# A change to a kernel

A Trainium2 kernel in Tile. Each change is traced through the code before it is run; then its result is given, and at the end why.

## The inputs

From the reference program:

~~~python
D_MODEL = 1024
BATCH = 1
SEQ = 256
DEPTH = 1
HEAD_DIM = 64
MOBA_HEADS = 8
MOBA_WIDTH = MOBA_HEADS * HEAD_DIM
MOBA_BLOCK = 256
MOBA_TOPK = 3
MOBA_Q_CHUNK = 16
DIFF_HEADS = 4
DIFF_QK_DIM = HEAD_DIM
DIFF_V_DIM = 2 * HEAD_DIM
DIFF_WIDTH = DIFF_HEADS * DIFF_V_DIM
MIX_WIDTH = MOBA_WIDTH + DIFF_WIDTH
IN_SPLITS = (MOBA_WIDTH, MOBA_WIDTH, MOBA_WIDTH,
             DIFF_HEADS * 2 * DIFF_QK_DIM, DIFF_HEADS * 2 * DIFF_QK_DIM, DIFF_WIDTH)
IN_COLS = sum(IN_SPLITS)
ATTN_Q_BLOCK = 128
ROPE_THETA = 10000.0
EPS = 1e-6
NEG_INF = -1e30
PEER_HEADS = 8
PEER_NKEYS = 128
PEER_EXPERTS = PEER_NKEYS * PEER_NKEYS
PEER_DK = 256
PEER_HALF = PEER_DK // 2
PEER_TOPK = 16
PEER_TOK_CHUNK = 128
kernel_name = "hymba_moba_diffattn_peer_layer"
_drawn_inputs = setup_inputs
def setup_inputs(seed: int = 0) -> dict:
    key = jax.random.key(seed)
    ks = jax.random.split(key, 20)
    f32 = jnp.float32
    def nrm(k, shape, scale):
        return jax.random.normal(k, shape, f32) * scale
    def gain(k, shape):
        return 1.0 + 0.01 * jax.random.normal(k, shape, f32)
    L = DEPTH
    return {
        "x": jax.random.normal(ks[0], (BATCH, SEQ, D_MODEL), f32),
        "attn_norm": gain(ks[1], (L, D_MODEL)),
        "w_in": nrm(ks[2], (L, D_MODEL, IN_COLS), D_MODEL ** -0.5),
        "q_norm_moba": gain(ks[3], (L, HEAD_DIM)),
        "k_norm_moba": gain(ks[4], (L, HEAD_DIM)),
        "q_norm_diff": gain(ks[5], (L, 2, DIFF_QK_DIM)),
        "k_norm_diff": gain(ks[6], (L, 2, DIFF_QK_DIM)),
        "lambda_q1": nrm(ks[7], (L, DIFF_QK_DIM), 0.1),
        "lambda_k1": nrm(ks[8], (L, DIFF_QK_DIM), 0.1),
        "lambda_q2": nrm(ks[9], (L, DIFF_QK_DIM), 0.1),
        "lambda_k2": nrm(ks[10], (L, DIFF_QK_DIM), 0.1),
        "moba_out_gain": gain(ks[11], (L, MOBA_HEADS, HEAD_DIM)),
        "diff_out_gain": gain(ks[12], (L, DIFF_HEADS, DIFF_V_DIM)),
        "w_out": nrm(ks[13], (L, MIX_WIDTH, D_MODEL), MIX_WIDTH ** -0.5),
        "ffn_norm": gain(ks[14], (L, D_MODEL)),
        "peer_query": nrm(ks[15], (L, D_MODEL, PEER_HEADS * PEER_DK), D_MODEL ** -0.5),
        "peer_sub_keys": nrm(ks[16], (L, PEER_HEADS, 2, PEER_NKEYS, PEER_HALF), PEER_HALF ** -0.5),
        "peer_down": nrm(ks[17], (L, PEER_EXPERTS, D_MODEL), D_MODEL ** -0.5),
        "peer_up": nrm(ks[18], (L, PEER_EXPERTS, D_MODEL), (PEER_HEADS * PEER_TOPK) ** -0.5),
    }
def setup_inputs(seed=0):
    import zlib
    import numpy as np
    out = dict(_drawn_inputs(seed))
    spreads = {}
    factors = {'attn_norm': 4.422,
     'q_norm_moba': 8.0,
     'k_norm_moba': 8.0,
     'q_norm_diff': 8.0,
     'k_norm_diff': 8.0,
     'lambda_k1': 29.152,
     'lambda_q2': 26.11,
     'lambda_k2': 38.515,
     'moba_out_gain': 50.525,
     'diff_out_gain': 64.0,
     'ffn_norm': 64.0,
     'lambda_q1': 8.0}
    for name, (base, spread) in spreads.items():
        noise = np.random.default_rng([zlib.crc32(name.encode()), seed]).standard_normal(out[name].shape)
        drawn = base * np.exp(spread * noise) if base else spread * noise
        out[name] = __import__('jax').numpy.asarray(drawn.astype(out[name].dtype))
    for name, factor in factors.items():
        out[name] = (out[name] * factor).astype(out[name].dtype)
    return out
~~~

## The kernel

This version passes the check below.

~~~python
import math
from contextlib import ExitStack
import numpy as np
import concourse.bass as bass
import concourse.tile as tile
from concourse import mybir
from concourse._compat import with_exitstack
FT = mybir.dt.float32
BF = mybir.dt.bfloat16
I32 = mybir.dt.int32
U32 = mybir.dt.uint32
AF = mybir.ActivationFunctionType
OP = mybir.AluOpType
AX = mybir.AxisListType
PSUM = bass.MemoryType.PSUM
P = 128
T = 256
NT = 2
D = 1024
KC = D // P
HD = 64
EPS = 1e-6
NKEY = 128
TOPK = 16
PH = 8
NSEL = PH * TOPK
NEG = -1e30
LAM0 = 0.8 - 0.6 * math.exp(-0.3 * 0)
PAIRS = [(a, b) for a in range(TOPK) for b in range(TOPK) if (a + 1) * (b + 1) <= TOPK]
NCAND = len(PAIRS)
RUNS = ((0, 1, 0, 8), (1, 1, 0, 4), (2, 1, 0, 2), (3, 1, 0, 2), (4, 4, 0, 1),
        (0, 1, 8, 8), (1, 1, 4, 4), (2, 1, 2, 3), (3, 1, 2, 2), (4, 1, 1, 2), (5, 3, 1, 1), (8, 8, 0, 1))
NHALF = 20
SEGS = ((0, 1, 16), (1, 1, 8), (2, 1, 5), (3, 1, 4), (4, 1, 3), (5, 1, 2), (6, 1, 2), (7, 1, 2), (8, 8, 1))
GT = 96
ST = T - GT
RING = 2
RING2 = 2
TRING = 7
JA = 36
WRING = 7
H_R, S_R = (3, 4, 6, 6, 6, 6, 5), 2
N_ACT = 2
OH = 2
@with_exitstack
def hymba_peer_kernel(ctx, tc, xT_d, x_d, an_d, fn_d, fnT_d, win_d, qkg_d, lam_d, og_d, wout_d,
                      wq_d, sk_d, uv_d, dn_d, rope_d, iop_d, outa_d, outb_d):
    nc = tc.nc
    V, S, G, PE = nc.vector, nc.scalar, nc.gpsimd, nc.tensor
    ctx.enter_context(tc.manual_schedule())
    left, right = ExitStack(), ExitStack()
    const = ctx.enter_context(tc.tile_pool(name="const", bufs=1))
    small = ctx.enter_context(tc.tile_pool(name="small", bufs=3))
    psA = ctx.enter_context(tc.tile_pool(name="psA", bufs=5, space=PSUM))
    psP = ExitStack()
    psB = psP.enter_context(tc.tile_pool(name="psB", bufs=3, space=PSUM))
    wts = left.enter_context(tc.tile_pool(name="wts", bufs=WRING))
    gat = ctx.enter_context(tc.tile_pool(name="gat", bufs=RING, side="right"))
    att = right.enter_context(tc.tile_pool(name="att", bufs=1, side="right"))
    aw = right.enter_context(tc.tile_pool(name="aw", bufs=2, side="right"))
    pj = ExitStack()
    pa = pj.enter_context(tc.tile_pool(name="pa", bufs=1, side="right"))
    pw = pj.enter_context(tc.tile_pool(name="pw", bufs=2, side="right"))
    def bcast(dst, src, n):
        nc.sync.dma_start(dst, bass.AP(tensor=src.tensor, offset=src.offset, ap=[[0, P], [1, n]]))
    def load_w(src, between=None):
        hs = []
        for hf in range(2):
            w = wts.tile([P, KC // 2, 512], FT, name="w")
            nc.sync.dma_start(w, src[:, hf * 4:hf * 4 + 4])
            hs.append(w)
            if between and hf == 0:
                between()
        return lambda k: hs[k // 4][:, k % 4]
    def ps():
        return psA.tile([P, 512], FT, name="psA")
    xT = [pa.tile([P, KC, P], FT, name=f"xT{t}") for t in range(NT)]
    x2 = [(att if t else const).tile([P, D], FT, name=f"x{t}") for t in range(NT)]
    an = pa.tile([P, KC], FT, name="an")
    nc.sync.dma_start(xT[0][:, :4], xT_d[0][:, :4])
    nc.scalar.dma_start(an, an_d)
    fnT = const.tile([P, KC], FT, name="fnT")
    rope = pa.tile([P, NT, 2, HD], FT, name="rope")
    qkg = pa.tile([P, 2, 6, HD], FT, name="qkg")
    lamt = pa.tile([P, 4, HD], FT, name="lamt")
    og = att.tile([P, D], FT, name="og")
    fn = att.tile([P, D], FT, name="fn")
    ij = pa.tile([P, P], I32, name="ij")
    G.iota(ij, pattern=[[1, P]], base=0, channel_multiplier=-1)
    ident = const.tile([P, P], FT, name="ident")
    V.tensor_scalar(ident, ij, 0.0, None, op0=OP.is_equal)
    identb = att.tile([P, P], BF, name="identb")
    V.tensor_scalar(identb, ij, 0.0, None, op0=OP.is_equal)
    maskb = att.tile([P, P], BF, name="maskb")
    V.tensor_scalar(maskb, ij, 0.0, NEG, op0=OP.is_gt, op1=OP.mult)
    iota = const.tile([P, NKEY], FT, name="iota")
    G.iota(iota, pattern=[[1, NKEY]], base=0, channel_multiplier=0, allow_small_or_imprecise_dtypes=True)
    def rsqrt(dst, ssq, n, mean):
        v = small.tile([P, n], FT, name="rs_v")
        a = small.tile([P, n], FT, name="rs_a")
        V.tensor_scalar(v, ssq, 1.0 / mean, EPS, op0=OP.mult, op1=OP.add)
        V.tensor_scalar(dst.bitcast(I32), v.bitcast(I32), 1, None, op0=OP.arith_shift_right)
        V.tensor_scalar(dst.bitcast(I32), dst.bitcast(I32), -1, 0x5F3759DF, op0=OP.mult, op1=OP.add)
        for _ in range(3):
            V.tensor_tensor(a, dst, v, op=OP.mult)
            V.scalar_tensor_tensor(a, a, -0.5, dst, op0=OP.mult, op1=OP.mult)
            V.scalar_tensor_tensor(dst, a, 1.5, dst, op0=OP.add, op1=OP.mult)
    def bc(t, n):
        return t[:, :, None].to_broadcast([P, t.shape[1], n])
    r1 = []
    def norm_in(tt):
        junk = aw.tile([P, D], FT, name="junk", tag="ex")
        ss = small.tile([P, 1], FT, name="ss1")
        for h in range(2):
            c = slice(4 * h, 4 * h + 4)
            V.tensor_tensor(xT[tt][:, c], xT[tt][:, c], an[:, c, None].to_broadcast([P, 4, P]), op=OP.mult)
        S.activation(junk, x2[tt], AF.Square, accum_out=ss)
        r = att.tile([P, 1], FT, name=f"r1_{tt}")
        rsqrt(r, ss, 1, D)
        r1.append(r)
    ropeC, ropeS = [], []
    def tables():
        for tt in range(NT):
            c = pa.tile([P, 6, HD], FT, name=f"rC{tt}")
            s = pa.tile([P, 6, HD], FT, name=f"rS{tt}")
            G.tensor_tensor(c, qkg[:, 0], rope[:, tt, 0, None, :].to_broadcast([P, 6, HD]), op=OP.mult)
            G.tensor_tensor(s, qkg[:, 1], rope[:, tt, 1, None, :].to_broadcast([P, 6, HD]), op=OP.mult)
            ropeC.append(c)
            ropeS.append(s)
    nlam = att.tile([P, 1], FT, name="nlam")
    def lambdas():
        le = pa.tile([P, 2], FT, name="le")
        lj = pa.tile([P, HD], FT, name="lj")
        for m in range(2):
            V.scalar_tensor_tensor(lj, lamt[:, 2 * m], 1.0, lamt[:, 2 * m + 1], op0=OP.mult, op1=OP.mult,
                                   accum_out=le[:, m:m + 1])
        S.activation(le, le, AF.Exp)
        V.tensor_tensor(nlam, le[:, 1:2], le[:, 0:1], op=OP.subtract)
        V.tensor_scalar(nlam, nlam, -LAM0, None, op0=OP.add)
        V.tensor_scalar(og[:, 512:], og[:, 512:], 1.0 - LAM0, None, op0=OP.mult)
    scale = HD ** -0.5
    DIFF, MOBA = 0, 1
    GRP = {0: (2, 2), 1: (4, 2), 2: (0, 1), 3: (1, 1)}
    W, qk, vals, pend, soft, outs, mixT = {}, {}, {}, {}, {}, {}, {}
    def proj(ci, tt):
        if ci not in W:
            W[ci] = load_w(win_d[ci])
        p = psB.tile([P, 512], FT, name="psB")
        for k in range(KC):
            PE.matmul(p, lhsT=xT[tt][:, k], rhs=W[ci](k), start=(k == 0), stop=(k == KC - 1))
        if ci >= 4:
            v = att.tile([P, 512], FT, name=f"v{ci}_{tt}")
            S.activation(v, p, AF.Copy, scale=r1[tt])
            vals[ci - 4, tt] = v
            return
        pr = pw.tile([P, 8, HD], FT, name="pr")
        S.activation(pr.rearrange("p h d -> p (h d)"), p, AF.Copy, scale=r1[tt])
        sq = aw.tile([P, 8, HD], FT, name="sq")
        S.activation(sq.rearrange("p h d -> p (h d)"), p, AF.Square, scale=r1[tt])
        ss = small.tile([P, 8], FT, name="ssq")
        V.tensor_reduce(ss, sq, axis=AX.X, op=OP.add)
        rs = small.tile([P, 8], FT, name="rsq")
        rsqrt(rs, ss, 8, HD)
        g0, n = GRP[ci]
        nh = 8 // n
        o = aw.tile([P, 8, HD], FT, name="qo")
        t = pw.tile([P, 8, HD], FT, name="qt")
        prv, ov, tv = (a.rearrange("p (h m) d -> p h m d", m=n) for a in (pr, o, t))
        for m in range(n):
            for hf in range(2):
                a = slice(hf * 32, hf * 32 + 32)
                b = slice(32 - hf * 32, 64 - hf * 32)
                G.tensor_tensor(tv[:, :, m, a], prv[:, :, m, b],
                                ropeS[tt][:, None, g0 + m, a].to_broadcast([P, nh, 32]), op=OP.mult)
            V.tensor_tensor(ov[:, :, m], prv[:, :, m],
                            ropeC[tt][:, None, g0 + m, :].to_broadcast([P, nh, HD]), op=OP.mult)
        G.tensor_tensor(o, o, t, op=OP.add)
        V.tensor_tensor(o, o, bc(rs, HD), op=OP.mult)
        pend[ci, tt] = o
    def turn(ci, tt):
        of = pend.pop((ci, tt)).rearrange("p h d -> p (h d)")
        pt = ps().rearrange("p (a b) -> p a b", b=P)
        for b in range(4):
            PE.transpose(pt[:, b], of[:, b * P:(b + 1) * P], ident)
        q = att.tile([P, 4, P], FT, name=f"qk{ci}_{tt}" if ci % 2 else f"qk{ci}")
        S.copy(q, pt)
        qk[ci, tt] = q
    def scores(tt, grp):
        cq = 2 * grp
        qT = qk[cq, tt]
        nk = (tt + 1) * P
        hb = 512 // nk
        ex = aw.tile([P, 8, nk], FT, name="ex")
        mx = small.tile([P, 8], FT, name="mx")
        z = small.tile([P, 8], FT, name="z")
        for b0 in range(0, 8, 2 * hb):
            pss = [ps().rearrange("p (a b) -> p a b", b=nk) for _ in range(2)]
            for j in range(hb):
                for par in range(2):
                    hd = b0 + 2 * j + par
                    p = pss[par]
                    rows = slice(64 * par, 64 * par + 64)
                    if tt:
                        PE.matmul(p[:, j, :P], lhsT=qT[rows, hd // 2], rhs=qk[cq + 1, 0][rows, hd // 2],
                                  start=True, stop=True)
                    PE.matmul(p[:, j, tt * P:], lhsT=identb, rhs=maskb, start=True, stop=False)
                    PE.matmul(p[:, j, tt * P:], lhsT=qT[rows, hd // 2], rhs=qk[cq + 1, tt][rows, hd // 2],
                              start=False, stop=True)
            for par in range(2):
                m = mx[:, b0 + par:b0 + 2 * hb:2]
                V.tensor_reduce(m, pss[par], axis=AX.X, op=OP.max)
                V.tensor_scalar(m, m, -scale, None, op0=OP.mult)
                for j in range(hb):
                    hd = b0 + 2 * j + par
                    S.activation(ex[:, hd], pss[par][:, j], AF.Exp, scale=scale, bias=mx[:, hd:hd + 1],
                                 accum_out=z[:, hd:hd + 1])
        rz = small.tile([P, 8], FT, name="rz")
        V.reciprocal(rz, z)
        if grp == DIFF:
            cf = small.tile([P, 4], FT, name="cf")
            rzv = rz.rearrange("p (h m) -> p h m", m=2)
            V.tensor_scalar(cf, rzv[:, :, 1], nlam, None, op0=OP.mult)
            for h in range(4):
                V.tensor_scalar(ex[:, 2 * h], ex[:, 2 * h], rz[:, 2 * h:2 * h + 1], None, op0=OP.mult)
                V.scalar_tensor_tensor(ex[:, 2 * h], ex[:, 2 * h + 1], cf[:, h:h + 1], ex[:, 2 * h],
                                       op0=OP.mult, op1=OP.add)
        soft[tt, grp] = ex, rz
    def probsT(tt, grp):
        ex, rz = soft.pop((tt, grp))
        nm, step = (4, 2) if grp == DIFF else (8, 1)
        nb = tt + 1
        blocks = [(h, kb) for h in range(nm) for kb in range(nb)]
        pT = att.tile([P, nm * nb, P], FT, name="pT", tag="pT")
        for i0 in range(0, len(blocks), 4):
            pt = ps().rearrange("p (a b) -> p a b", b=P)
            for j, (h, kb) in enumerate(blocks[i0:i0 + 4]):
                PE.transpose(pt[:, j], ex[:, h * step, kb * P:(kb + 1) * P], ident)
            S.copy(pT[:, i0:i0 + 4], pt)
        soft[tt, grp] = pT, rz
    def attend(tt, grp):
        pT, rz = soft.pop((tt, grp))
        nm, dv = (4, 128) if grp == DIFF else (8, 64)
        nb = tt + 1
        po = ps().rearrange("p (a b) -> p a b", b=dv)
        for h in range(nm):
            for kb in range(nb):
                PE.matmul(po[:, h], lhsT=pT[:, h * nb + kb],
                          rhs=vals[grp, kb][:, h * dv:(h + 1) * dv], start=(kb == 0), stop=(kb == nb - 1))
        o = aw.tile([P, nm, dv], FT, name="ao", tag="qo")
        sq = aw.tile([P, nm, dv], FT, name="sq")
        ss = small.tile([P, nm], FT, name="ssq")
        rs = small.tile([P, nm], FT, name="rsq")
        if grp == DIFF:
            S.copy(o, po)
            V.tensor_scalar(sq, o, 2.0 ** 67, -2.0 ** 67, op0=OP.min, op1=OP.max)
            S.activation(sq, sq, AF.Square, scale=2.0 ** -8)
            V.tensor_reduce(ss, sq, axis=AX.X, op=OP.add)
            fin = small.tile([P, nm], FT, name="fin")
            V.tensor_scalar(fin, ss, 2.0 ** 112, None, op0=OP.is_lt)
            V.tensor_scalar(ss, ss, 2.0 ** 112, None, op0=OP.min)
            rsqrt(rs, ss, nm, dv * 2.0 ** -16)
            V.tensor_tensor(rs, rs, fin, op=OP.mult)
        else:
            V.tensor_tensor(o, po, bc(rz, dv), op=OP.mult)
            S.activation(sq, o, AF.Square)
            V.tensor_reduce(ss, sq, axis=AX.X, op=OP.add)
            rsqrt(rs, ss, nm, dv)
        c0 = 512 * (1 - grp)
        V.tensor_tensor(o, o, bc(rs, dv), op=OP.mult)
        of = o.rearrange("p h d -> p (h d)")
        V.tensor_tensor(of, of, og[:, c0:c0 + 512], op=OP.mult)
        outs[tt, grp] = of
    def mixturn(tt, grp):
        of = outs.pop((tt, grp))
        pt = ps().rearrange("p (a b) -> p a b", b=P)
        for b in range(4):
            PE.transpose(pt[:, b], of[:, b * P:(b + 1) * P], ident)
        mt = att.tile([P, 4, P], FT, name=f"mT{grp}")
        S.copy(mt, pt)
        mixT[tt, grp] = mt
    wops = {}
    def wout(tt, grp):
        for n in range(2):
            if (tt, grp) == (0, MOBA):
                W["o", n] = load_w(wout_d[n])
            if grp == MOBA:
                wops[tt, n] = psB.tile([P, 512], FT, name="psB") if 2 * tt + n < 3 else ps()
            for i in range(4):
                k = i + 4 * (1 - grp)
                PE.matmul(wops[tt, n], lhsT=mixT[tt, grp][:, i], rhs=W["o", n](k),
                          start=(k == 0), stop=(k == KC - 1))
    xn, xgT, r2 = {}, {}, {}
    xnTd = const.tile([P, KC, ST], FT, name="xnTd")
    x2T = const.tile([P, KC, ST], FT, name="x2T")
    def resid(tt):
        for n in range(2):
            c = slice(n * 512, (n + 1) * 512)
            V.tensor_tensor(x2[tt][:, c], wops.pop((tt, n)), x2[tt][:, c], op=OP.add)
        xgT[tt] = rt1.tile([P, KC, P], FT, name=f"xgT{tt}")
        for c0 in range(0, KC, 4):
            pt = ps().rearrange("p (a b) -> p a b", b=P)
            for b in range(4):
                PE.transpose(pt[:, b], x2[tt][:, (c0 + b) * P:(c0 + b + 1) * P], ident)
            V.tensor_tensor(xgT[tt][:, c0:c0 + 4], pt, fnT[:, c0:c0 + 4, None].to_broadcast([P, 4, P]), op=OP.mult)
            if tt:
                S.copy(x2T[:, c0:c0 + 4, :P], pt)
            else:
                S.copy(x2T[:, c0:c0 + 4, P:], pt[:, :, GT:])
    def norm(tt):
        junk = aw.tile([P, D], FT, name="junk", tag="ex")
        ss = small.tile([P, 1], FT, name="ss1")
        S.activation(junk, x2[tt], AF.Square, accum_out=ss)
        r2[tt] = const.tile([P, 1], FT, name=f"r2_{tt}")
        rsqrt(r2[tt], ss, 1, D)
        xn[tt] = const.tile([P, D], FT, name="xn0") if tt == 0 else aw.tile([P, D], FT, name="xn1", tag="ex")
        V.scalar_tensor_tensor(xn[tt], x2[tt], r2[tt], fn, op0=OP.mult, op1=OP.mult)
    def turnx(tt):
        for c0 in range(0, KC, 4):
            pt = ps().rearrange("p (a b) -> p a b", b=P)
            for b in range(4):
                PE.transpose(pt[:, b], xn[tt][:, (c0 + b) * P:(c0 + b + 1) * P], ident)
            if tt:
                S.copy(xnTd[:, c0:c0 + 4, :P], pt)
            else:
                S.copy(xnTd[:, c0:c0 + 4, P:], pt[:, :, GT:])
    A, B = 0, 1
    def more():
        nc.sync.dma_start(xT[0][:, 4:], xT_d[0][:, 4:])
    W[2] = load_w(win_d[2], more)
    nc.scalar.dma_start(x2[0], x_d[0:P])
    nc.scalar.dma_start(rope, rope_d)
    bcast(qkg, qkg_d, 2 * 6 * HD)
    norm_in(A)
    tables()
    W[3] = load_w(win_d[3])
    nc.sync.dma_start(xT[1], xT_d[1])
    nc.sync.dma_start(x2[1], x_d[P:])
    proj(2, A)
    norm_in(B)
    proj(3, A)
    proj(2, B)
    turn(2, A)
    bcast(og, og_d, D)
    bcast(lamt, lam_d, 4 * HD)
    bcast(fn, fn_d, D)
    nc.sync.dma_start(fnT, fnT_d)
    proj(5, A)
    turn(3, A)
    scores(A, MOBA)
    turn(2, B)
    proj(3, B)
    lambdas()
    proj(0, A)
    probsT(A, MOBA)
    attend(A, MOBA)
    proj(5, B)
    turn(3, B)
    proj(1, A)
    turn(0, A)
    mixturn(A, MOBA)
    proj(0, B)
    proj(4, A)
    turn(1, A)
    scores(A, DIFF)
    proj(1, B)
    turn(0, B)
    probsT(A, DIFF)
    attend(A, DIFF)
    proj(4, B)
    turn(1, B)
    pj.close()
    rt1 = left.enter_context(tc.tile_pool(name="rt1", bufs=1))
    rt = left.enter_context(tc.tile_pool(name="rt", bufs=2))
    wout(A, MOBA)
    mixturn(A, DIFF)
    wout(A, DIFF)
    resid(A)
    scores(B, MOBA)
    norm(A)
    scores(B, DIFF)
    iop = rt1.tile([P, NCAND], FT, name="iop")
    bcast(iop, iop_d, NCAND)
    sk = rt1.tile([P, 2 * PH, NKEY], FT, name="sk")
    nc.scalar.dma_start(sk, sk_d)
    eid = const.tile([P, NSEL], I32, name="eid")
    gate = [const.tile([P, NSEL], FT, name=f"gate{t}") for t in range(NT)]
    ef = [const.tile([P, NSEL], FT, name=f"ef{t}") for t in range(NT)]
    qs, scs, rs1 = {}, {}, {}
    def query(tt, c4):
        if tt == 0:
            W["q", c4] = load_w(wq_d[c4])
        w = W["q", c4]
        q = rt.tile([P, 4, P], FT, name="qs")
        p = ps().rearrange("p (a b) -> p a b", b=P)
        for c in range(4):
            for k in range(KC):
                PE.matmul(p[:, c], lhsT=w(k)[:, c * P:(c + 1) * P], rhs=xgT[tt][:, k], start=(k == 0), stop=(k == KC - 1))
        S.copy(q, p)
        qs[tt, c4] = q
    def keys(tt, c4):
        sc = rt.tile([P, 4, NKEY], FT, name="sc")
        p = ps().rearrange("p (a b) -> p a b", b=NKEY)
        q = qs.pop((tt, c4))
        for c in range(4):
            PE.matmul(p[:, c], lhsT=q[:, c], rhs=sk[:, c4 * 4 + c], start=True, stop=True)
        S.activation(sc.rearrange("p a b -> p (a b)"), p.rearrange("p a b -> p (a b)"), AF.Copy, scale=r2[tt])
        scs[tt, c4] = sc
    def sums(eng, dst, src, runs):
        o = 0
        for a0, na, b0, nb in runs:
            d = dst[:, :, o:o + na * nb]
            if na == 1:
                eng.tensor_tensor(d, src[:, :, 1, b0:b0 + nb], src[:, :, 0, a0:a0 + 1].to_broadcast([P, 2, nb]), op=OP.add)
            else:
                eng.tensor_tensor(d, src[:, :, 0, a0:a0 + na], src[:, :, 1, b0:b0 + 1].to_broadcast([P, 2, na]), op=OP.add)
            o += na * nb
    def route1(tt, c4):
        sc = scs.pop((tt, c4))
        ts_ = rt.tile([P, 2, 2, TOPK], FT, name="tops")
        ti = rt.tile([P, 2, 2, TOPK], U32, name="topi")
        s2 = rt.tile([P, 4, NKEY], FT, name="s2")
        hm = [(ts_[:, n // 2, n % 2], ti[:, n // 2, n % 2], sc[:, n], s2[:, n]) for n in range(4)]
        for t, i, a, b in hm:
            V.max(t[:, :8], a)
        for t, i, a, b in hm:
            V.max_index(i[:, :8], t[:, :8], a)
        for t, i, a, b in hm:
            V.match_replace(b, t[:, :8], a, -3.0e38)
        for t, i, a, b in hm:
            V.max(t[:, 8:], b)
        for t, i, a, b in hm:
            V.max_index(i[:, 8:], t[:, 8:], b)
        tf = rt.tile([P, 2, 2, TOPK], FT, name="tf")
        V.tensor_copy(tf, ti)
        V.tensor_scalar(tf[:, :, 0], tf[:, :, 0], float(NKEY), None, op0=OP.mult)
        cs = rt.tile([P, 2, NCAND], FT, name="cs")
        ci = rt.tile([P, 2, NCAND], FT, name="ci")
        sums(G, ci, tf, RUNS)
        sums(V, cs, ts_, [(a0, na, 0, nb) for a0, na, nb in SEGS])
        best = rt.tile([P, 2, TOPK], FT, name="best")
        pos = rt.tile([P, 2, TOPK], U32, name="pos")
        s3 = rt.tile([P, 2, NCAND], FT, name="s3")
        for h in range(2):
            V.max(best[:, h, :8], cs[:, h])
        for h in range(2):
            V.max_index(pos[:, h, :8], best[:, h, :8], cs[:, h])
        for h in range(2):
            V.match_replace(s3[:, h], best[:, h, :8], cs[:, h], -3.0e38)
        for h in range(2):
            V.max(best[:, h, 8:], s3[:, h])
        for h in range(2):
            V.max_index(pos[:, h, 8:], best[:, h, 8:], s3[:, h])
        posf = rt.tile([P, 2, TOPK], FT, name="posf")
        V.tensor_copy(posf, pos)
        hits = []
        for k0, n in ((0, NHALF), (8, NCAND)):
            e = rt.tile([P, 2, 8, n], FT, name=f"hit{k0}")
            V.tensor_tensor(e, iop[:, None, None, :n].to_broadcast([P, 2, 8, n]),
                            posf[:, :, k0:k0 + 8, None].to_broadcast([P, 2, 8, n]), op=OP.is_equal)
            for h in range(2):
                G.tensor_tensor(e[:, h], e[:, h], ci[:, h, None, :n].to_broadcast([P, 8, n]), op=OP.mult)
            hits.append(e)
        c0 = c4 * 2 * TOPK
        g = gate[tt][:, c0:c0 + 2 * TOPK].rearrange("p (h k) -> p h k", h=2)
        V.tensor_tensor(g, best, best[:, :, 0:1].to_broadcast([P, 2, TOPK]), op=OP.subtract)
        S.activation(g, g, AF.Exp)
        rs1[tt, c4] = hits, g
    def route2(tt, c4):
        hits, g = rs1.pop((tt, c4))
        c0 = c4 * 2 * TOPK
        fv = ef[tt][:, c0:c0 + 2 * TOPK].rearrange("p (h k) -> p h k", h=2)
        for i, e in enumerate(hits):
            V.tensor_reduce(fv[:, :, 8 * i:8 * i + 8], e, axis=AX.X, op=OP.add)
        if tt == 0:
            V.tensor_copy(eid[:, c0:c0 + 2 * TOPK], ef[tt][:, c0:c0 + 2 * TOPK])
        gz = small.tile([P, 2], FT, name="gz")
        V.tensor_reduce(gz, g, axis=AX.X, op=OP.add)
        V.reciprocal(gz, gz)
        V.tensor_tensor(g, g, bc(gz, TOPK), op=OP.mult)
    rows, dots = {}, {}
    rings, made = [gat] * RING, [0]
    def issue():
        while made[0] < NSEL and len(rows) < len(rings):
            k = made[0]
            made[0] += 1
            rows[k] = rings[k % len(rings)].tile([P, 2 * D], FT, name="uv")
            G.indirect_dma_start(out=rows[k][:GT], out_offset=None, in_=uv_d,
                                 in_offset=bass.IndirectOffsetOnAxis(ap=eid[:GT, k:k + 1], axis=0))
    def finish(k):
        uv, h = rows.pop(k), dots.pop(k)
        w = small.tile([P, 1], FT, name="wv")
        V.tensor_tensor(w[:GT], h[:GT], gate[0][:GT, k:k + 1], op=OP.mult)
        if k % 2 == 0 and ng[0] == ST:
            V.scalar_tensor_tensor(x2[0][:GT], uv[:GT, D:], w[:GT], x2[0][:GT], op0=OP.mult, op1=OP.add)
        else:
            S.activation(uv[:GT, D:], uv[:GT, D:], AF.Copy, scale=w[:GT])
            G.tensor_tensor(x2[0][:GT], x2[0][:GT], uv[:GT, D:], op=OP.add)
        issue()
    def slots():
        issue()
        for k in range(NSEL):
            if k:
                finish(k - 1)
            h = small.tile([P, 1], FT, name="hdot")
            V.scalar_tensor_tensor(rows[k][:GT, :D], rows[k][:GT, :D], 1.0, xn[0][:GT], op0=OP.mult, op1=OP.mult,
                                   accum_out=h[:GT])
            S.activation(h[:GT], h[:GT], AF.Gelu)
            dots[k] = h
            yield k
        finish(NSEL - 1)
        nc.scalar.dma_start(outa_d, x2[0][:GT])
        while True:
            yield NSEL
    slot = slots()
    done = [0]
    def gather(n):
        for _ in range(n):
            next(slot)
            done[0] += 1
    halves, nh, ng = [], [0], [0]
    def weight(j, n=1):
        return halves[0][:, j:j + n] if j < JA else halves[1][:, j - JA:j - JA + n]
    def hidden(n):
        for _ in range(n):
            j, g = nh[0], ng[0]
            if j >= JA * len(halves) and j < JA or j >= NKEY or j >= JA and len(halves) < 2:
                return
            nh[0] += 1
            w = tabs[0].tile([P, KC, P], FT, name="dn", tag="tab")
            nc.sync.dma_start(w, dn_d[j])
            p = ps()
            for k in range(KC):
                PE.matmul(p[:, :ST], lhsT=w[:, k], rhs=xnTd[:, k], start=(k == 0), stop=(k == KC - 1))
            wt = weight(j)[:, 0]
            if g:
                h = tabs[1].tile([P, ST], FT, name="h")
                S.activation(h[:, :g], p[:, :g], AF.Gelu)
            if g < ST:
                S.activation(wt[:, g:], p[:, g:ST], AF.Gelu)
            if g:
                V.tensor_tensor(wt[:, :g], h[:, :g], wt[:, :g], op=OP.mult)
    tabs = []
    query(0, 0)
    probsT(B, MOBA)
    attend(B, MOBA)
    keys(0, 0)
    probsT(B, DIFF)
    attend(B, DIFF)
    mixturn(B, MOBA)
    wout(B, MOBA)
    mixturn(B, DIFF)
    route1(0, 0)
    wout(B, DIFF)
    query(0, 1)
    resid(B)
    norm(B)
    query(1, 0)
    turnx(B)
    turnx(A)
    route2(0, 0)
    keys(0, 1)
    gather(1)
    right.close()
    psP.close()
    gat2 = ctx.enter_context(tc.tile_pool(name="gat2", bufs=RING2, side="right"))
    rings += [gat2] * RING2
    tabs += [ctx.enter_context(tc.tile_pool(name=n, bufs=b, side="right"))
             for n, b in (("tab", TRING), ("hp", 3))]
    wa = ctx.enter_context(tc.tile_pool(name="wa", bufs=1, side="right"))
    halves.append(wa.tile([P, JA, ST], FT, name="wa"))
    ctx.enter_context(left)
    order = [(0, 1), (1, 0), (1, 1), (0, 2), (1, 2), (0, 3), (1, 3)]
    for n, o in enumerate(order):
        if n + 2 < len(order):
            query(*order[n + 2])
        if n + 1 < len(order):
            keys(*order[n + 1])
        hidden(H_R[n])
        route1(*o)
        if n:
            route2(*order[n - 1])
        gather(S_R)
    route2(*order[-1])
    left.close()
    gp = ctx.enter_context(tc.tile_pool(name="gp", bufs=1))
    oh = ctx.enter_context(tc.tile_pool(name="oh", bufs=OH))
    lists = []
    for tt in (1, 0):
        ei = gp.tile([P, NSEL], I32, name="ei")
        li = gp.tile([P, 2, NSEL], I32, name="li")
        lf = gp.tile([P, 2, NSEL], FT, name="lf")
        V.tensor_copy(ei, ef[tt])
        V.tensor_scalar(li[:, 0], ei, 7, None, op0=OP.arith_shift_right)
        V.tensor_scalar(li[:, 1], ei, 127, None, op0=OP.bitwise_and)
        V.tensor_copy(lf, li)
        lt = gp.tile([P, 3, P], FT, name=f"lt{tt}")
        p = ps().rearrange("p (a b) -> p a b", b=P)
        for m in range(3):
            PE.transpose(p[:, m], lf[:, m] if m < 2 else gate[tt], ident)
        S.copy(lt, p[:, :3])
        lists.append(lt)
    psO = ctx.enter_context(tc.tile_pool(name="psO", bufs=1, space=PSUM))
    halves.append(gp.tile([P, NKEY - JA, ST], FT, name="wb"))
    cols = [(0, t) for t in range(P)] + [(1, t) for t in range(GT, P)]
    def onehots(q):
        ab = oh.tile([P, 2, 4, NKEY], FT, name="oab")
        l, t0 = cols[q]
        for m, n in ((1, N_ACT), (0, 4)):
            V.tensor_tensor(ab[:, m, :n], iota[:, None, :].to_broadcast([P, n, NKEY]),
                            lists[l][:, m, t0:t0 + n, None].to_broadcast([P, n, NKEY]), op=OP.is_equal)
        for i in range(N_ACT):
            S.activation(ab[:, 1, i], ab[:, 1, i], AF.Copy, scale=lists[l][:, 2, t0 + i:t0 + i + 1])
        for i in range(N_ACT, 4):
            V.tensor_scalar(ab[:, 1, i], iota, lists[l][:, 1, t0 + i:t0 + i + 1], lists[l][:, 2, t0 + i:t0 + i + 1],
                            op0=OP.is_equal, op1=OP.mult)
        return ab[:, 0], ab[:, 1]
    ahead = [onehots(q) for q in range(0, 4 * OH, 4)]
    for q in range(0, ST, 4):
        a, b = ahead.pop(0)
        p = ps().rearrange("p (a b) -> p a b", b=NKEY)
        for i in range(4):
            PE.matmul(p[:, i], lhsT=a[:, i], rhs=b[:, i], start=True, stop=True)
        if q + 4 * OH < ST:
            ahead.append(onehots(q + 4 * OH))
        for j0, j1, done_ in ((0, JA, True), (JA, nh[0], True), (nh[0], NKEY, False)):
            if j1 > j0:
                o = weight(j0, j1 - j0)[:, :, q:q + 4].rearrange("p j t -> p t j")
                if done_:
                    V.tensor_tensor(o, o, p[:, :, j0:j1], op=OP.mult)
                else:
                    S.copy(o, p[:, :, j0:j1])
        ng[0] = q + 4
        if q % 8 == 4:
            hidden(2)
            gather(1)
    acc = [psO.tile([P, 512], FT, name=f"acc{b}") for b in range(3)]
    s0 = done[0]
    for j in range(NKEY):
        hidden(1)
        u = tabs[0].tile([P, D], FT, name="up", tag="tab")
        nc.sync.dma_start(u, uv_d.rearrange("(i j) d -> j i d", j=NKEY)[j, :, D:])
        w = weight(j)[:, 0]
        for c in range(KC):
            PE.matmul(acc[c // 3][:, (c % 3) * ST:(c % 3 + 1) * ST], lhsT=u[:, c * P:(c + 1) * P], rhs=w,
                      start=(j == 0 and c % 3 == 0), stop=(j == NKEY - 1 and c in (2, 5, 7)))
        gather((j + 1) * (NSEL + 1 - s0) // NKEY + s0 - done[0])
    for b in range(3):
        n = min(3, KC - 3 * b)
        o = x2T[:, 3 * b:3 * b + n]
        V.tensor_tensor(o, acc[b][:, :n * ST].rearrange("p (c t) -> p c t", t=ST), o, op=OP.add)
        nc.sync.dma_start(outb_d[:, 3 * b:3 * b + n], o)
def kernel(x, attn_norm, w_in, q_norm_moba, k_norm_moba, q_norm_diff, k_norm_diff,
           lambda_q1, lambda_k1, lambda_q2, lambda_k2, moba_out_gain, diff_out_gain,
           w_out, ffn_norm, peer_query, peer_sub_keys, peer_down, peer_up):
    import concourse.bacc as bacc
    from concourse.bass_utils import run_bass_kernel_spmd
    f = lambda a: np.asarray(a)
    x2d = f(x)[0]
    order = [3, 4, 0, 1, 5, 2]
    win = f(w_in)[0].reshape(KC, P, 6, 512).transpose(2, 1, 0, 3)[order]
    wout = f(w_out)[0].reshape(KC, P, 2, 512).transpose(2, 1, 0, 3)
    wq = f(peer_query)[0].reshape(KC, P, 4, 512).transpose(2, 1, 0, 3)
    sk = f(peer_sub_keys)[0].reshape(2 * PH, NKEY, 128).transpose(2, 0, 1)
    uv = np.concatenate([f(peer_down)[0], f(peer_up)[0]], axis=1)
    dn = f(peer_down)[0].reshape(NKEY, NKEY, KC, P).transpose(1, 3, 2, 0)
    qkg = np.concatenate([f(q_norm_moba), f(k_norm_moba), f(q_norm_diff)[0], f(k_norm_diff)[0]], axis=0)
    qkg = np.stack([qkg, np.concatenate([qkg[:, 32:], qkg[:, :32]], axis=1)])
    lam = np.concatenate([f(lambda_q1), f(lambda_k1), f(lambda_q2), f(lambda_k2)], axis=0)
    og = np.concatenate([f(moba_out_gain).reshape(-1), f(diff_out_gain).reshape(-1)])
    inv = 1.0 / (np.float32(10000.0) ** (np.arange(0, HD, 2, dtype=np.float32) / np.float32(HD)))
    ang = np.arange(T, dtype=np.float32)[:, None] * inv[None, :].astype(np.float32)
    cos, sin = np.cos(ang).astype(np.float32), np.sin(ang).astype(np.float32)
    rope = np.stack([np.concatenate([cos, cos], 1), np.concatenate([-sin, sin], 1)], axis=1)
    rope = rope.reshape(NT, P, 2, HD).transpose(1, 0, 2, 3)
    flat = {p: i for i, p in enumerate(PAIRS)}
    iop = np.array([flat[a, b] for a0, na, b0, nb in RUNS for a in range(a0, a0 + na) for b in range(b0, b0 + nb)],
                   np.float32)
    ins = [
        ("xT", x2d.T.reshape(KC, P, NT, P).transpose(2, 1, 0, 3)),
        ("x", x2d),
        ("an", f(attn_norm)[0].reshape(KC, P).T),
        ("fn", f(ffn_norm)[0]),
        ("fnT", f(ffn_norm)[0].reshape(KC, P).T),
        ("win", win),
        ("qkg", qkg),
        ("lam", lam),
        ("og", og),
        ("wout", wout),
        ("wq", wq),
        ("sk", sk),
        ("uv", uv),
        ("dn", dn),
        ("rope", rope),
        ("iop", iop),
    ]
    nc = bacc.Bacc("TRN2", target_bir_lowering=False, num_devices=1)
    arrays, args = {}, []
    for name, a in ins:
        a = np.ascontiguousarray(a)
        arrays[f"in_{name}_dram"] = a
        args.append(nc.dram_tensor(f"in_{name}_dram", a.shape, mybir.dt.from_np(a.dtype), kind="ExternalInput").ap())
    args.append(nc.dram_tensor("out_0_dram", (GT, D), FT, kind="ExternalOutput").ap())
    args.append(nc.dram_tensor("out_1_dram", (P, KC, ST), FT, kind="ExternalOutput").ap())
    with tile.TileContext(nc) as tc:
        hymba_peer_kernel(tc, *args)
    r = run_bass_kernel_spmd(nc, [arrays], core_ids=[0])
    top, rest = r.results[0]["out_0_dram"], r.results[0]["out_1_dram"]
    rest = rest.transpose(2, 1, 0).reshape(ST, D)
    return np.concatenate([top, rest[P:], rest[:P]], axis=0).reshape(1, T, D)
~~~

## The check

Each version is built for the chip and then run in the instruction-level simulator with its race detector on. The run must end, and the outputs must be finite and agree with the reference within bounds. A version can fail by a data race, a semaphore race, a deadlock, NaN or inf, wrong values, a read of memory that it has not written, or a refusal by the build. The simulator fills memory that was never written with NaN and refuses most reads of bytes that still belong to an earlier tile. Tile gives a tile its slot at its first write; tiles of one tag take their slots in the order in which the code first writes them, while other ready work may be reordered; a deadlock over slots is found when the kernel is built.

## Change 1, to the kernel above

~~~diff
--- before.py
+++ after.py
@@ -32,16 +32,20 @@
         (0, 1, 8, 8), (1, 1, 4, 4), (2, 1, 2, 3), (3, 1, 2, 2), (4, 1, 1, 2), (5, 3, 1, 1), (8, 8, 0, 1))
 NHALF = 20
 SEGS = ((0, 1, 16), (1, 1, 8), (2, 1, 5), (3, 1, 4), (4, 1, 3), (5, 1, 2), (6, 1, 2), (7, 1, 2), (8, 8, 1))
-GT = 96
+GT = 88
 ST = T - GT
+T0D = P - GT
 RING = 2
-RING2 = 2
+RING2 = 1
+RING3 = 1
 TRING = 7
-JA = 36
+JA = 44
 WRING = 7
-H_R, S_R = (3, 4, 6, 6, 6, 6, 5), 2
+H_R, S_R, H_L = (3, 5, 6, 6, 7, 7, 7), 3, 3
 N_ACT = 2
 OH = 2
+H_O = (1, 1, 2)
+U_END = 4
 @with_exitstack
 def hymba_peer_kernel(ctx, tc, xT_d, x_d, an_d, fn_d, fnT_d, win_d, qkg_d, lam_d, og_d, wout_d,
                       wq_d, sk_d, uv_d, dn_d, rope_d, iop_d, outa_d, outb_d):
@@ -387,7 +391,7 @@
     ef = [const.tile([P, NSEL], FT, name=f"ef{t}") for t in range(NT)]
     qs, scs, rs1 = {}, {}, {}
     def query(tt, c4):
-        if tt == 0:
+        if ("q", c4) not in W:
             W["q", c4] = load_w(wq_d[c4])
         w = W["q", c4]
         q = rt.tile([P, 4, P], FT, name="qs")
@@ -509,15 +513,14 @@
             yield k
         finish(NSEL - 1)
         nc.scalar.dma_start(outa_d, x2[0][:GT])
-        while True:
-            yield NSEL
+        yield NSEL
     slot = slots()
     done = [0]
     def gather(n):
-        for _ in range(n):
+        for _ in range(min(n, NSEL + 1 - done[0])):
             next(slot)
             done[0] += 1
-    halves, nh, ng = [], [0], [0]
+    halves, nh, ng, nu = [], [0], [0], [0]
     def weight(j, n=1):
         return halves[0][:, j:j + n] if j < JA else halves[1][:, j - JA:j - JA + n]
     def hidden(n):
@@ -526,6 +529,7 @@
             if j >= JA * len(halves) and j < JA or j >= NKEY or j >= JA and len(halves) < 2:
                 return
             nh[0] += 1
+            nu[0] += 1
             w = tabs[0].tile([P, KC, P], FT, name="dn", tag="tab")
             nc.sync.dma_start(w, dn_d[j])
             p = ps()
@@ -568,8 +572,25 @@
              for n, b in (("tab", TRING), ("hp", 3))]
     wa = ctx.enter_context(tc.tile_pool(name="wa", bufs=1, side="right"))
     halves.append(wa.tile([P, JA, ST], FT, name="wa"))
+    lst = ctx.enter_context(tc.tile_pool(name="lst", bufs=1, side="right"))
     ctx.enter_context(left)
-    order = [(0, 1), (1, 0), (1, 1), (0, 2), (1, 2), (0, 3), (1, 3)]
+    lists = {}
+    def turnlist(tt):
+        t0 = 0 if tt else GT
+        n = P - t0
+        lt = lst.tile([P, 3, n], FT, name=f"lt{tt}")
+        ei = lst.tile([P, n], I32, name="ei")
+        li = lt.bitcast(I32)
+        p = ps().rearrange("p (a b) -> p a b", b=P)
+        PE.transpose(p[:, 0], ef[tt], ident)
+        PE.transpose(p[:, 1], gate[tt], ident)
+        V.tensor_copy(ei, p[:, 0, t0:])
+        S.copy(lt[:, 2], p[:, 1, t0:])
+        V.tensor_scalar(li[:, 0], ei, 7, None, op0=OP.arith_shift_right)
+        V.tensor_scalar(li[:, 1], ei, 127, None, op0=OP.bitwise_and)
+        V.tensor_copy(lt[:, :2], li[:, :2])
+        lists[tt] = lt
+    order = [(0, 1), (1, 0), (1, 1), (1, 2), (1, 3), (0, 2), (0, 3)]
     for n, o in enumerate(order):
         if n + 2 < len(order):
             query(*order[n + 2])
@@ -579,29 +600,19 @@
         route1(*o)
         if n:
             route2(*order[n - 1])
+            if order[n - 1] == (1, 3):
+                turnlist(1)
         gather(S_R)
+    hidden(H_L)
     route2(*order[-1])
+    turnlist(0)
     left.close()
     gp = ctx.enter_context(tc.tile_pool(name="gp", bufs=1))
+    halves.append(gp.tile([P, NKEY - JA, ST], FT, name="wb"))
     oh = ctx.enter_context(tc.tile_pool(name="oh", bufs=OH))
-    lists = []
-    for tt in (1, 0):
-        ei = gp.tile([P, NSEL], I32, name="ei")
-        li = gp.tile([P, 2, NSEL], I32, name="li")
-        lf = gp.tile([P, 2, NSEL], FT, name="lf")
-        V.tensor_copy(ei, ef[tt])
-        V.tensor_scalar(li[:, 0], ei, 7, None, op0=OP.arith_shift_right)
-        V.tensor_scalar(li[:, 1], ei, 127, None, op0=OP.bitwise_and)
-        V.tensor_copy(lf, li)
-        lt = gp.tile([P, 3, P], FT, name=f"lt{tt}")
-        p = ps().rearrange("p (a b) -> p a b", b=P)
-        for m in range(3):
-            PE.transpose(p[:, m], lf[:, m] if m < 2 else gate[tt], ident)
-        S.copy(lt, p[:, :3])
-        lists.append(lt)
+    rings += [ctx.enter_context(tc.tile_pool(name="gat3", bufs=RING3))] * RING3
     psO = ctx.enter_context(tc.tile_pool(name="psO", bufs=1, space=PSUM))
-    halves.append(gp.tile([P, NKEY - JA, ST], FT, name="wb"))
-    cols = [(0, t) for t in range(P)] + [(1, t) for t in range(GT, P)]
+    cols = [(1, t) for t in range(P)] + [(0, t) for t in range(T0D)]
     def onehots(q):
         ab = oh.tile([P, 2, 4, NKEY], FT, name="oab")
         l, t0 = cols[q]
@@ -614,6 +625,9 @@
             V.tensor_scalar(ab[:, 1, i], iota, lists[l][:, 1, t0 + i:t0 + i + 1], lists[l][:, 2, t0 + i:t0 + i + 1],
                             op0=OP.is_equal, op1=OP.mult)
         return ab[:, 0], ab[:, 1]
+    nu[0], u0, s0 = 0, nh[0], done[0]
+    def pace():
+        gather(max(0, s0 + nu[0] * (NSEL + 1 - s0) // (2 * NKEY - u0 - U_END) - done[0]))
     ahead = [onehots(q) for q in range(0, 4 * OH, 4)]
     for q in range(0, ST, 4):
         a, b = ahead.pop(0)
@@ -630,11 +644,9 @@
                 else:
                     S.copy(o, p[:, :, j0:j1])
         ng[0] = q + 4
-        if q % 8 == 4:
-            hidden(2)
-            gather(1)
+        hidden(H_O[q // 4 % len(H_O)])
+        pace()
     acc = [psO.tile([P, 512], FT, name=f"acc{b}") for b in range(3)]
-    s0 = done[0]
     for j in range(NKEY):
         hidden(1)
         u = tabs[0].tile([P, D], FT, name="up", tag="tab")
@@ -643,7 +655,8 @@
         for c in range(KC):
             PE.matmul(acc[c // 3][:, (c % 3) * ST:(c % 3 + 1) * ST], lhsT=u[:, c * P:(c + 1) * P], rhs=w,
                       start=(j == 0 and c % 3 == 0), stop=(j == NKEY - 1 and c in (2, 5, 7)))
-        gather((j + 1) * (NSEL + 1 - s0) // NKEY + s0 - done[0])
+        nu[0] += 1
+        pace()
     for b in range(3):
         n = min(3, KC - 3 * b)
         o = x2T[:, 3 * b:3 * b + n]
~~~

### Trace

1. Hunks in order.
 - Constants: `GT` 96→88, so ST=168 and `T0D`=40. `RING2` 2→1, `RING3`=1, `JA` 44, `S_R` 3, and new `H_L`, `H_O`, `U_END`.
 - `query` loads a weight on first use.
 - `slots`/`gather`: the generator ends and the count is capped.
 - `hidden` adds the counter `nu`.
 - Pool `lst` and `turnlist` replace the list code. `order` is permuted.
 - `hidden(H_L)` is added, `wb` comes before `oh`, and `gat3` joins `rings`.
 - `cols` now keys `lists` by tile.
 - `pace` replaces the fixed gather steps.

2. Shapes with ST=168. `xnTd` and `x2T` take 128 columns from tile 1 and `pt[:, :, GT:]`, 40 columns, from tile 0. An accumulator bank holds 3*168*4=2016 B, under 2048. `psA` 5 plus `psO` 3 is 8 banks. The host joins 88 rows, then `rest[P:]` (40), then 128, which is token order.

3. Space in the routing phase is near the limit, so bytes are added with 32 B padding.
 - const: x0 4096, fnT 32, ident and iota 1024, xnTd and x2T 10752, r2 64, xn0 4096, eid 512, gate 1024, ef 1024 = 22624. small: 13 tags*3*32=1248.
 - left: wts 7*8192=57344. rt1 8192+224+8192=16608. rt: qs, sc, s2 6144; tops, topi, tf 768; cs, ci, s3 1248; best, pos, posf 384; hits 1280+3200; in all 13024*2=26048. Sum 100000.
 - right: gat 16384, gat2 8192, tab 28672, hp 3*672=2016, wa 44*168*4=29568, lst 1536+480+512=2528. Sum 87360.
 - Total 211232 B, against about 208 KiB (212992) usable in the Trainium skill's SBUF page. It fits with 1760 B, though that figure is approximate.

4. Other space points. Just before `right.close()`, with `att` at 45664 and `aw` at 24576, the total is 22624+1248+100000+16384+70240=210496, smaller. After `left.close()`, wb is 84*168*4=56448, with oh 8192 and gat3 8192: far below.

5. Does the permuted `order` break a weight or a gather index? The first use of q2 is query (1,2) and of q3 is (1,3); `("q", c4) not in W` loads each once, and (0,2), (0,3) reuse them. The four halves of `wout` are free by then, as is q0 after query (1,0), so seven slots suffice. Gather columns 0..31 need `route2(0, 0)`, which runs before the loop; made stays at 24 by the loop's end. No index is read before it is written.

6. `turnlist(1)` runs at n=5, after `route2(1, 3)`; all four chunks of tile 1 are complete. `turnlist(0)` follows `route2(0, 3)`. In it both transposes are fp32 into one bank at disjoint columns and nothing accumulates. V reads PSUM as its only tensor input. `li` views `lt`; planes 0 and 1 are written as int32, then copied to float at the same addresses element for element. Plane 2 comes from S. Tile 0's list has 40 columns, and `cols` indexes 0..39 for it. The tag `ei` has shapes 512 B and 160 B in one slot, used in order.

7. Hidden counts: the `H_R` sum 41 plus `H_L` 3 is 44=JA, so `wa` fills exactly. The one-hot loop has 42 trips; `H_O` adds 56, so nh=100. Rows 44..99 are multiplied or written by `S.copy` depending on `nh[0]`: a row made at g has `wt[:, g:]` written by Gelu and `[:g]` already copied. The last 28 rows are made in the final loop ahead of their use. `pace` ends at nu=84+128=212 over a divisor of 208, and the cap holds the total at 129, which includes the output DMA.

8. Ring of gathered rows: `rings[k % len(rings)].tile(...)`, guarded only by `len(rows) < len(rings)`. Does each change of length keep the pools within their buffers? `gat` has 2 buffers, `gat2` 1, `gat3` 1.
 - First call, length 2: k=0,1 in `gat`. done=1.
 - Length 3, `[gat, gat, gat2]`: finish(0) leaves row 1; issue k=2→gat2, k=3→gat (row 0's slot). finish(1): k=4→gat. From there k replaces k-3 in the same pool. Sound.

9. Second growth. Seven rounds of `gather(S_R)` give done=1+21=22. Slot 21 has been dotted; live rows are 21 (gat), 22 (22%3=1, gat), 23 (23%3=2, gat2), and made=24. Then `gat3` makes the length 4. The first `gather` after this runs finish(21), leaving 22 in gat and 23 in gat2.
 - issue k=24: 24%4=0→gat, into row 21's slot. Row 21's G add was traced just before. Fine.
 - `len(rows)` is 3 <4, so issue k=25: 25%4=1→gat. `gat` holds 22 and 24, and its two buffers are taken.

10. What frees a slot for 25? Row 22's slot frees after its dot, the S scaling and `G.tensor_tensor(x2[0][:GT], ..., uv[:GT, D:])` in finish(22). Row 22 is even, but `ng[0] == ST` is false at the early trips, so the G branch is taken. That add is written after `G.indirect_dma_start` of k=25, on the same G queue. The DMA waits for row 22's release, and the release waits for an add behind the DMA. The Trainium skill gives GpSimd's queue as strict FIFO, so nothing overtakes at run time.

11. Could the other buffer help? Row 24 has even later readers. Could the scheduler move the add before the DMA? `tc.manual_schedule()` wraps the whole kernel, which points to the written order; how far it binds is not printed. The next issue repeats the pattern: finish(22) leaves 23 in gat2, and k=26, 26%4=2→gat2, wants the single buffer row 23 holds.

12. The old code is a useful contrast. It grew 2→4 at done=1: k=2,3→gat2 and k=4→gat with only row 1 live there, then k=5→gat after row 1. No pool overfilled. The new 3→4 change at made=24 misaligns the live rows, because 22 and 23 were placed by modulo 3.

13. Weighing. Values, bank sizes, lists and accumulation close cleanly, and space fits by 1760 B. The ring remap is the first real fault: at k=25 a third live row is asked of a two-buffer pool, and the G work that would free it comes later in the same queue. The build is expected to report a slot deadlock. The remaining doubt is whether the scheduler may lift G's add over the blocked gather.

Verdict before the run: it deadlocks (chance of passing: 24 in 100).

### Result

The version deadlocked.

~~~text
DeadlockException: Deadlock detected!
Tile uv_3092 (needed by I-3095, InstDMACopy from kernel.py::491) is waiting for a slot of tag 'uv' (without tag= or offset=, a tile's tag is its name) of pool 'gat' (bufs=2); all of that tag's slots are held by uv_2924, uv_3088.
Tile dn_3581 (needed by I-3582, InstDMACopy from kernel.py::534) is waiting for a slot of tag 'tab' of pool 'tab' (bufs=7); all of that tag's slots are held by dn_3368, dn_3383, dn_3424, dn_3454, dn_3495, dn_3510, dn_3551.
If the tiles on a line above must be live at the same time, raise bufs= for their tag or give some of them another tag.
  line 717, in kernel: with tile.TileContext(nc) as tc:
~~~

## Trying a fix

Steps 9 and 10 found it: `uv_3092` would be k=25, its holders `uv_2924` and `uv_3088` rows 22 and 24, in `gat` (bufs=2). The `tab` line likely follows from that stall. Repair: each row returns its own pool for reuse, so growth cannot remap live rows.

~~~diff
--- before.py
+++ after.py
@@ -482,15 +482,17 @@
         V.reciprocal(gz, gz)
         V.tensor_tensor(g, g, bc(gz, TOPK), op=OP.mult)
-    rows, dots = {}, {}
+    rows, dots, held = {}, {}, {}
     rings, made = [gat] * RING, [0]
     def issue():
-        while made[0] < NSEL and len(rows) < len(rings):
+        while made[0] < NSEL and rings:
             k = made[0]
             made[0] += 1
-            rows[k] = rings[k % len(rings)].tile([P, 2 * D], FT, name="uv")
+            held[k] = rings.pop(0)
+            rows[k] = held[k].tile([P, 2 * D], FT, name="uv")
             G.indirect_dma_start(out=rows[k][:GT], out_offset=None, in_=uv_d,
                                  in_offset=bass.IndirectOffsetOnAxis(ap=eid[:GT, k:k + 1], axis=0))
     def finish(k):
         uv, h = rows.pop(k), dots.pop(k)
+        rings.append(held.pop(k))
         w = small.tile([P, 1], FT, name="wv")
         V.tensor_tensor(w[:GT], h[:GT], gate[0][:GT, k:k + 1], op=OP.mult)
~~~

`rings` becomes a list of free buffers. After the second growth `finish(21)` leaves `gat3` and `gat` free, so k=24 takes `gat3` and k=25 row 21's place in `gat`; later rows replace the row just finished. Its readers precede the new gather in the code. No space is added. The risk left is a second fault behind the stall, in the `tab` ring or the reordered lists, but their counts and orders recount cleanly. Chance of passing: 88 in 100.

The patched version passed the check.

The run passes with the ring's token rule as the only edit, so the `tab` ring needed no repair. The fault is cured: all four buffers stay in use, and neither added order nor a loss of the change shows. Setting the list at the second growth to `gat`, `gat3`, `gat`, `gat2` would also fit the live rows. The patched version was not run on a chip.

## Why change 1 failed

A tile waits while every slot of its tag and pool is held; the message states this rule, and `bufs` counts per tag and pool, so the total `len(rows) < len(rings)` does not protect one pool. Before the change the ring grew only once, after slot 0: the first picks at length 4 found row 1 alone in `gat`, and from then on each row replaced the one four earlier.

On a chip. The build stops while the instructions are being ordered, so no program exists and nothing reaches a chip.

The trace in hindsight. The verdict was right, and steps 9 and 10 decided it. The message settles step 11's open doubt, "how far it binds is not printed": the ordering did not lift the add past the blocked gather. Step 11's second collision, 26 % 4 = 2 on `gat2` against row 23, cannot arise in the patched version, because a row takes only a buffer that was newly added to the list or returned to it. The space of step 3, with its approximate 1760 B margin, the lists and the pacing stand unchanged there and pass the check.

To carry over. When a ring that picks its pool by `k % len(rings)` is lengthened while rows are live, list each live row's pool under the old length and count the next picks under the new one against each pool's `bufs`, not only the total. Then check whether the instruction that frees the slot is issued behind the one that waits for it.
